# A change to a kernel

A Trainium2 kernel in raw Bass. Each change is traced through the code before it is run; then its result is given, and at the end why.

## The inputs

From the reference program:

~~~python
D_MODEL = 1024
BATCH = 1
SEQ = 256
DEPTH = 2
GRID_W = 64
NA_HEADS = 8
NA_HEAD_DIM = 64
NA_WIDTH = NA_HEADS * NA_HEAD_DIM
NA_WIN_R = 8
NA_WIN_C = 16
DA_HEADS = 4
DA_HEAD_DIM = 64
DA_V_DIM = 2 * DA_HEAD_DIM
DA_WIDTH = DA_HEADS * DA_V_DIM
MIX_WIDTH = NA_WIDTH + DA_WIDTH
IN_COLS = 4 * NA_WIDTH + 4 * DA_WIDTH
Q_BLOCK = 128
T5_BUCKETS = 32
T5_MAX_EXACT = 8
T5_MAX_DIST = 128
NORM_EPS = 1e-6
SUBLN_EPS = 1e-5
N_MEM = 256
N_MIXERS = 3
HEAD_DIM = 64
MIX_HEADS = 12
MIX_WIDTH_2 = MIX_HEADS * HEAD_DIM
XA_HEADS = 4
XA_WIDTH = XA_HEADS * HEAD_DIM
OUT_IN = MIX_WIDTH_2 + XA_WIDTH
ROPE_THETA = 500000.0
ROT_DIM = HEAD_DIM // 4
LN_EPS = 1e-5
RMS_EPS = 1e-6
DEEPNORM_ALPHA = (2.0 * DEPTH) ** 0.25
DEEPNORM_BETA = (8.0 * DEPTH) ** -0.25
NSA_KV_HEADS = 4
NSA_GROUP = MIX_HEADS // NSA_KV_HEADS
NSA_KV_WIDTH = NSA_KV_HEADS * HEAD_DIM
CMP_LEN = 32
CMP_STRIDE = 16
CMP_HIDDEN = 128
SEL_BLOCK = 64
SEL_TOPK = 16
WINDOW = 512
NSA_QBLOCK = 32
MLA_Q_RANK = 256
MLA_V = 64
def setup_inputs(seed=0):
    out = dict(first_inputs(seed))
    for name, value in second_inputs(seed + 1).items():
        if name != "x":
            out[name + "_2"] = value
    return out
def setup_inputs(seed=0):
    import zlib
    import numpy as np
    out = dict(_drawn_inputs(seed))
    spreads = {}
    factors = {'norm_g': 3.612,
     'na_rpb': 4.175,
     'subln_g': 8.0,
     'final_g': 4.54,
     'nsa_cmp_pe_2': 5.167,
     'mla_q_norm_2': 8.0,
     'mla_kv_norm_2': 8.0,
     'moe_b_grp_2': 7.693,
     'moe_b_exp_2': 6.194}
    for name, (base, spread) in spreads.items():
        noise = np.random.default_rng([zlib.crc32(name.encode()), seed]).standard_normal(out[name].shape)
        drawn = base * np.exp(spread * noise) if base else spread * noise
        out[name] = __import__('jax').numpy.asarray(drawn.astype(out[name].dtype))
    for name, factor in factors.items():
        out[name] = (out[name] * factor).astype(out[name].dtype)
    return out
~~~

## The kernel

This version passes the check below. Parts that the changes do not touch are left out, as marked.

~~~python
import math
from contextlib import ExitStack
import concourse.bass as bass
import numpy as np
from concourse import mybir
F32 = mybir.dt.float32
I32 = mybir.dt.int32
ALU = mybir.AluOpType
ACT = mybir.ActivationFunctionType
AX = mybir.AxisListType
P = 128
S = 256
D = 1024
NC = D // P
NEG = -1.0e30
LOW = -3.0e38
DEPTH = 2
ALPHA = (2.0 * DEPTH) ** 0.25
# ... lines 19 to 24 stand in the diff
    def __init__(self, sem):
        self.sem = sem
        self.n = 0
        self.todo = []
        self.known = {}
    def wait(self, *toks):
        for tok in toks:
            for sem, value in tok:
                if self.known.get(id(sem), 0) < value:
                    self.known[id(sem)] = value
                    self.todo.append(lambda e, sem=sem, value=value: e.wait_ge(sem, value))
# ... lines 36 to 49 stand in the diff
class Buf:
    def __init__(self, mem):
        self.ap = mem[tuple(slice(None) for _ in mem.shape)]
        self.free = []
class Ring:
    def __init__(self, bufs):
        self.bufs = bufs
        self.i = 0
    def get(self):
        b = self.bufs[self.i % len(self.bufs)]
        self.i += 1
        return b
def build_program(nc, T, out):
    with ExitStack() as ctx:
        def sb(name, shape, dt=F32):
            return ctx.enter_context(nc.sbuf_tensor(name, shape, dt))
        def sem(name):
            return ctx.enter_context(nc.semaphore(name))
        pe, dve, act, pool, sp = (Queue(sem("s_" + n)) for n in ("pe", "dve", "act", "pool", "sp"))
        banks = [Buf(ctx.enter_context(nc.psum_tensor(f"ps{i}", [P, 512], F32))) for i in range(8)]
        ringA, ringT, ringO = Ring(banks[0:4]), Ring(banks[4:6]), Ring(banks[6:8])
        x = sb("x", [P, 2, D])
# ... lines 72 to 80 stand in the diff
        mv = sb("mv", [P, 2, 2, S])
        gb = sb("gb", [P, 2, D])
        small = sb("small", [P, 1024])
        st = sb("st", [P, 1536])
        ident = sb("ident", [P, P])
        caus = sb("caus", [P, S])
        ringSb = Ring([Buf(sb(f"sb{i}", [P, 2, S])) for i in range(3)])
        ringE = Ring([Buf(sb(f"e{i}", [P, 2, S])) for i in range(4)])
        ringP = Ring([Buf(sb(f"p{i}", [P, 2, S])) for i in range(2)])
        slots = [sb(f"w{i}", [P, 4096]) for i in range(NSLOT)]
        slot_sem = [sem(f"s_w{i}") for i in range(NSLOT)]
        cols = [0]
        def stat(n):
            cols[0] += n
            assert cols[0] <= 1536
            return st[:, cols[0] - n:cols[0]]
        scol = [0]
# ... lines 98 to 102 left out
        def load(pairs, *toks, q=None):
            s = sem(f"s_l{nload[0]}")
            nload[0] += 1
            for dst, src in pairs:
                (q or act).dma(dst, src, s, *toks)
            return [(s, 16 * len(pairs))]
        units = []
        def w_unit(src, c0, n):
            chunks = src.shape[0] // P
            def f(slot):
                return [(slot[:, 0:chunks * n].rearrange("p (c n) -> p c n", n=n),
                         src.rearrange("(c p) n -> p c n", p=P)[:, :, c0:c0 + n])]
            units.append(f)
        def kv_unit(slot):
            v = slot[:, :].rearrange("p (c k j d) -> p c k j d", c=NC, k=4, j=2)
            return [(v[:, c, :, j, :], T["nsa_w_in_2"][0, P * c:P * c + P, 768 + 256 * j:1024 + 256 * j].rearrange("p (k d) -> p k d", k=4))
                    for j in range(2) for c in range(NC)]
        def cmp_unit(slot):
            return [(slot[64 * j:64 * j + 64, :].rearrange("p (l n) -> p l n", l=32),
                     T["nsa_cmp_w1_2"][0, j].rearrange("(l d) n -> d l n", d=64)) for j in range(2)]
        def uq_unit(slot):
            return [(slot[:, 0:2304].rearrange("p (c n) -> p c n", c=2),
                     T["mla_w_uq_2"][0].rearrange("(c p) n -> p c n", p=P)),
                    (slot[:, 2304:3840], T["mla_w_ukv_2"][0])]
        for l in range(DEPTH):
            for u in range(8):
                w_unit(T["w_in"][l], 512 * u, 512)
            for u in range(2):
                w_unit(T["w_out"][l], 512 * u, 512)
        for l in range(DEPTH):
            w_unit(T["mem_w_kv_2"][l], 0, 512)
        for l in range(DEPTH):
            if l == 0:
                for c0, n in ((0, 384), (384, 384), (768, 512), (1280, 512), (1792, 512), (2304, 292)):
                    if c0 == 768:
                        units.append(kv_unit)
                    else:
                        w_unit(T["nsa_w_in_2"][0], c0, n)
                units.append(cmp_unit)
            else:
                w_unit(T["mla_w_in_2"][0], 0, 416)
                w_unit(T["mla_w_in_2"][0], 416, 256)
# ... lines 145 to 154 stand in the diff
        def fetch(u, toks):
            if u < len(units):
                k = u % NSLOT
                for dst, src in units[u](slots[k]):
                    sp.dma(dst, src, slot_sem[k], toks)
                    landed[k] += 16
                ready[u] = [(slot_sem[k], landed[k])]
        def weights(n=None, chunks=NC):
            u = taken[0]
            taken[0] += 1
            w = slots[u % NSLOT]
            if n:
                w = w[:, 0:chunks * n].rearrange("p (c n) -> p c n", n=n)
            return u, w, ready[u]
        def done(u, toks):
            fetch(u + NSLOT, toks)
        def group(pairs, out_ap, *toks):
            pe.wait(*toks)
            for i, (l, r) in enumerate(pairs):
                fn = I(nc.tensor.matmul, out_ap, l, r, start=(i == 0), stop=(i == len(pairs) - 1))
                if i == len(pairs) - 1:
                    return pe.run(fn)
                pe.quiet(fn)
        def flip(out_ap, in_ap):
            k = in_ap.shape[0]
            return I(nc.tensor.transpose, out_ap, in_ap, ident[0:k, 0:k])
        turn = [0]
        def evac(out_ap, in_ap, *toks, scale=None, eng=None):
            turn[0] += 1
            if eng is None:
                eng = act if turn[0] % 2 else dve
            if eng is act:
                return act.run(I(nc.scalar.activation, out_ap, in_ap, ACT.Copy, scale=1.0 if scale is None else scale), *toks)
            if scale is None:
                return dve.run(I(nc.vector.tensor_copy, out_ap, in_ap), *toks)
            return dve.run(I(nc.vector.tensor_scalar, out_ap, in_ap, scale, None, ALU.mult), *toks)
        def flip_all(src, dst, nch, *toks, gain=None):
            got = []
            for c2 in range(0, nch, 2):
                n = min(2, nch - c2)
                b = ringT.get()
                pe.wait(b.free, *toks)
                for i in range(n):
                    for t in range(2):
                        fn = flip(b.ap[:, (i * 2 + t) * P:(i * 2 + t + 1) * P], src[:, t, (c2 + i) * P:(c2 + i + 1) * P])
                        if i == n - 1 and t == 1:
                            tok = pe.run(fn)
                        else:
                            pe.quiet(fn)
                if gain is None:
                    b.free = evac(dst[:, c2:c2 + n, :], b.ap[:, 0:n * S].rearrange("p (c s) -> p c s", c=n), tok)
# ... lines 206 to 209 left out
                got = got + b.free
# ... lines 211 to 255 left out
        oneh.free = t1
        scr = nc.dram_tensor("t5_scratch", (P, 2048), F32, kind="Internal").ap()
        t_y = load([(scr, u5)], t_u5)
# ... lines 259 to 280 left out
        def attention(jobs):
            def scores(j):
                j["E"], j["sum"], j["tE"] = [], [], []
                for q, k in j["parts"]:
                    b = ringA.get()
                    bs = b.ap.rearrange("p (t k) -> p t k", t=2)
                    pe.wait(b.free, *j["toks"])
                    for t in range(2):
                        n = P if j["causal"] and t == 0 else S
                        fn = I(nc.tensor.matmul, bs[:, t, 0:n], q(t), k[:, 0:n], start=True, stop=True)
                        tok = pe.run(fn) if t else pe.quiet(fn)
                    mx, nm, sm = stat2("mx"), stat2("nm"), stat2("sm")
                    if j["bias"]:
                        z = ringSb.get()
                        src = z.ap
# ... lines 296 to 301 left out
                    else:
                        z = b
                        src = bs
# ... lines 305 to 307 left out
                    E = ringE.get()
# ... lines 309 to 318 left out
            def turned(j):
                E = j["E"][0]
# ... lines 321 to 344 left out
                pe.wait(b.free, tE)
                todo = [(0, 0), (0, 1), (1, 1)] if j["causal"] else [(0, 0), (0, 1), (1, 0), (1, 1)]
                for i, (kc, t) in enumerate(todo):
                    fn = flip(b.ap[:, (kc * 2 + t) * P:(kc * 2 + t + 1) * P], E.ap[:, t, kc * P:(kc + 1) * P])
                    tok = pe.run(fn) if i == len(todo) - 1 else pe.quiet(fn)
                E.free = tok
                PT = ringP.get()
# ... lines 352 to 359 left out
            def values(j):
                b = ringO.get()
                PT, dv = j["PT"], j["dv"]
                pe.wait(b.free, j["tPT"])
# ... lines 364 to 381 left out
        def cols_T(w, c0, n, rhs, dst, scale, tw, *toks):
            got = []
            for c2 in range(0, n // P, 2):
# ... lines 385 to 390 left out
                got = got + b.free
# ... lines 392 to 405 left out
        def project_out(t_y, add):
            t_T = flip_all(y, hT.ap, NC, t_y, hT.free)
            for half in range(2):
                u, w, tw = weights(512)
# ... lines 410 to 417 left out
        for l in range(DEPTH):
# ... lines 419 to 429 left out
            t_h = flip_all(xn.ap, hT.ap, NC, t1, hT.free, t_const, gain=ng[:, 8 * l:8 * l + 8])
            xn.free = t_h
            t_pr = []
            for a in range(2):
                for i in range(2):
                    u, w, tw = weights(512)
# ... lines 436 to 438 left out
                for i in range(2):
                    u, w, tw = weights(512)
                    if i == 0:
                        got = []
                        act.wait(t_vv)
                        dve.wait(t_vv)
                        tok = rows(w, 0, 512, hT.ap, tw, copy_rows(lambda t: vv[:, t, 512 * a:512 * a + 512], got), t_h)
                        t_pr = t_pr + got
                    else:
# ... lines 448 to 451 left out
                        t_gate = []
# ... lines 453 to 456 left out
            for t in range(2):
                gv = sg[:, t, 512:1024].rearrange("p (h d) -> p h d", h=4)
                t_G = pool.run(I(nc.gpsimd.tensor_tensor,
                    gv, gv, sub[:, 128 * l:128 * l + 128].unsqueeze(1).broadcast_to([P, 4, 128]), ALU.mult), t_gate, t_sub)
            jobs = []
            t_out = []
# ... lines 463 to 504 left out
            def add(t, half, ps, tok):
# ... lines 506 to 512 left out
            t_y = hT.free
        rstd, tok = row_rstd(lambda t: x[:, t, :], D, 1e-6, t_x)
        t_g = load([(gb[:, 0, :], T["final_g"].partition_broadcast(P))], t_out)
# ... lines 516 to 519 left out
        xn.free = tok
# ... lines 521 to 524 left out
        for l in range(DEPTH):
            u, w, tw = weights(512)
            g, _ = cols_T(w, 0, 256, memT, mkT[:, l], None, tw, t_mT)
            got = []
# ... lines 529 to 534 left out
        t1 = load([(pos_i[:, :], T["posT"])])
        t1 = dve.run(I(nc.vector.tensor_copy, posf, pos_i[:, :]), t1)
# ... lines 537 to 548 left out
        for part in range(3):
            c = float(np.float32(rest)) if part == 2 else float(np.floor(rest * 2.0 ** (7 + 11 * part)) / 2.0 ** (7 + 11 * part))
            rest -= c
            t2 = dve.run(I(nc.vector.scalar_tensor_tensor, out=ang, in0=kf, scalar=-c, in1=ang, op0=ALU.mult, op1=ALU.add), t2)
        t2 = dve.run(I(nc.vector.tensor_scalar, ang[:, :, 1, :], ang[:, :, 1, :], math.pi / 2, None, ALU.add), t2)
        t2 = dve.run(I(nc.vector.tensor_scalar, ang, ang, 3.1415925, -3.1415925, ALU.min, ALU.max), t2)
        t_trig = act.run(I(nc.scalar.activation, trig, ang, ACT.Sin), t2)
        def rope(view, heads, half, f0, tmp, tsl, np_, *toks):
            nt = view.shape[1]
            sn = trig[0:np_, tsl, 0, f0:f0 + half].unsqueeze(2).broadcast_to([np_, nt, heads, half])
            cs = trig[0:np_, tsl, 1, f0:f0 + half].unsqueeze(2).broadcast_to([np_, nt, heads, half])
            a, b = view[:, :, :, 0:half], view[:, :, :, half:2 * half]
            n = nt * heads * half
            tm = [tmp[0:np_, i * n:(i + 1) * n].rearrange("p (t h d) -> p t h d", t=nt, h=heads) for i in range(4)]
            for t in range(nt):
                for o, i0, i1 in ((0, a, cs), (1, b, sn), (2, a, sn), (3, b, cs)):
                    tok = dve.run(I(nc.vector.tensor_tensor, tm[o][:, t], i0[:, t], i1[:, t], ALU.mult), t_trig, *toks)
            for t in range(nt):
                dve.run(I(nc.vector.tensor_tensor, a[:, t], tm[0][:, t], tm[1][:, t], ALU.subtract), tok)
                tok2 = dve.run(I(nc.vector.tensor_tensor, b[:, t], tm[2][:, t], tm[3][:, t], ALU.add), tok)
            return tok2
        def layer_norm(i, j, t_z, z):
            t_gl = load([(gb[:, 0, :], T["ln_g_2"][i, j].partition_broadcast(P)),
                         (gb[:, 1, :], T["ln_b_2"][i, j].partition_broadcast(P))], gb_free_box[0])
            mv2, rstd = stat(4), stat(2)
            for t in range(2):
                bs = stat(12)
                for h in range(2):
                    tok = dve.run(I(nc.vector.bn_stats, bs[:, 6 * h:6 * h + 6], z[:, t, 512 * h:512 * h + 512]), t_z)
                tok = dve.run(I(nc.vector.bn_aggr, mv2[:, 2 * t:2 * t + 2], bs), tok)
            tok = rsqrt(rstd, mv2[:, 1:4:2], 1.0, 1e-5, tok)
            got = []
            for t in range(2):
                tk = dve.run(I(nc.vector.tensor_scalar, z[:, t, :], z[:, t, :], mv2[:, 2 * t:2 * t + 1], rstd[:, t:t + 1],
                                                           ALU.subtract, ALU.mult), tok)
                tk = dve.run(I(nc.vector.tensor_tensor, z[:, t, :], z[:, t, :], gb[:, 0, :], ALU.mult), tk, t_gl)
                got = got + dve.run(I(nc.vector.tensor_tensor, x[:, t, :], z[:, t, :], gb[:, 1, :], ALU.add), tk)
            gb_free_box[0] = got
            return got
        gb_free_box = [gb_free]
        def cross_jobs(l, q_of, t_q, t_ok, t_out):
            jobs = []
            for h in range(4):
                def finish(ps, r, tok, h=h):
                    for t in range(2):
                        c = slice(768 + 64 * h, 832 + 64 * h)
                        tk = dve.run(I(nc.vector.tensor_scalar, y[:, t, c], ps[:, t, :], r.ap[:, t:t + 1], None, ALU.mult), tok, t_ok)
                    r.free = tk
                    t_out.extend(tk)
                    return tk
                o, c = 64 * (h % 2), h // 2
                jobs.append(dict(parts=[(lambda t, o=o, c=c: q_of[o:o + 64, c, t * P:(t + 1) * P], mkT[o:o + 64, l, c, :])],
                                 bias=None, causal=False, scale=1.0, lam=None, v=lambda kc, h=h: mv[:, l, kc, 64 * h:64 * h + 64],
                                 dv=64, toks=[t_q, t_mem], finish=finish))
            return jobs
# ... lines 604 to 620 stand in the diff
                a = W[:, used[0]:used[0] + n]
                used[0] += n
                if len(dims) == 2:
                    return a.rearrange("p (a b) -> p a b", a=dims[0])
                if len(dims) == 3:
                    return a.rearrange("p (a b c) -> p a b c", a=dims[0], b=dims[1])
                return a
            chain = [tok + t_rw + t_const]
            def v(fn):
                chain[0] = dve.run(fn, chain[0])
            lg = tmp(2, 20)
            v(I(nc.vector.tensor_tensor, lg, b.ap[:, 0:40].rearrange("p (t n) -> p t n", t=2),
                                        rb.unsqueeze(1).broadcast_to([P, 2, 20]), ALU.add))
            b.free = chain[0]
            one_to_four = tmp(4)
            for i in range(4):
                v(I(nc.vector.memset, one_to_four[:, i:i + 1], float(4 - i)))
            o4 = one_to_four.unsqueeze(1).broadcast_to([P, 2, 4])
            def softmax4(src):
                m, ee, s, r, p = tmp(2), tmp(2, 4), tmp(2), tmp(2), tmp(2, 4)
                v(I(nc.vector.tensor_reduce, m, src, AX.X, ALU.max))
                v(I(nc.vector.tensor_tensor, ee, src, m.unsqueeze(2).broadcast_to([P, 2, 4]), ALU.subtract))
                chain[0] = act.run(I(nc.scalar.activation, ee, ee, ACT.Exp), chain[0])
                v(I(nc.vector.tensor_reduce, s, ee, AX.X, ALU.add))
                v(I(nc.vector.reciprocal, r, s))
                v(I(nc.vector.tensor_tensor, p, ee, r.unsqueeze(2).broadcast_to([P, 2, 4]), ALU.mult))
                return p
            def first_max(p):
                m, q, k, o = tmp(2), tmp(2, 4), tmp(2), tmp(2, 4)
                v(I(nc.vector.tensor_reduce, m, p, AX.X, ALU.max))
                v(I(nc.vector.tensor_tensor, q, p, m.unsqueeze(2).broadcast_to([P, 2, 4]), ALU.is_equal))
                v(I(nc.vector.tensor_tensor, q, q, o4, ALU.mult))
                v(I(nc.vector.tensor_reduce, k, q, AX.X, ALU.max))
                v(I(nc.vector.tensor_tensor, o, o4, k.unsqueeze(2).broadcast_to([P, 2, 4]), ALU.is_equal))
                return m, o
            pg = softmax4(lg[:, :, 0:4])
            gp, og = first_max(pg)
            sel, le = tmp(2, 16), tmp(2, 4)
            for t in range(2):
                v(I(nc.vector.tensor_tensor, sel[:, t].rearrange("p (g e) -> p g e", g=4),
                                                 lg[:, t, 4:20].rearrange("p (g e) -> p g e", g=4),
                                                 og[:, t].unsqueeze(2).broadcast_to([P, 4, 4]), ALU.mult))
            v(I(nc.vector.tensor_reduce, le, sel.rearrange("p t (g e) -> p t e g", g=4), AX.X, ALU.add))
            pe4 = softmax4(le)
            m1, o1 = first_max(pe4)
            pm = tmp(2, 4)
            v(I(nc.vector.scalar_tensor_tensor, out=pm, in0=o1, scalar=-4.0, in1=pe4, op0=ALU.mult, op1=ALU.add))
            m2, o2 = first_max(pm)
            s12 = tmp(2)
            v(I(nc.vector.tensor_tensor, s12, m1, m2, ALU.add))
            v(I(nc.vector.reciprocal, s12, s12))
            g1, g2 = tmp(2), tmp(2)
            for m, g, o in ((m1, g1, o1), (m2, g2, o2)):
                v(I(nc.vector.tensor_tensor, g, m, s12, ALU.mult))
# ... lines 675 to 753 stand in the diff
            def add(t, half, ps, tok):
                c = slice(512 * half, 512 * half + 512)
                tk = dve.run(I(nc.vector.scalar_tensor_tensor, out=xn.ap[:, t, c], in0=x[:, t, c], scalar=ALPHA, in1=ps,
                                                              op0=ALU.mult, op1=ALU.add), tok, xn.free)
                t_z.extend(tk)
                return tk
            project_out(t_out, add)
            return layer_norm(l, 0, t_z, xn.ap)
        t_T = flip_all(x, hT.ap, NC, t_x, hT.free)
        QN = nat[:, 0:2560].rearrange("p (t n) -> p t n", t=2)
        t_n = []
        act.wait(t_nat)
        dve.wait(t_nat)
        for G in range(2):
            u, w, tw = weights(384)
            def use(t, ps, tok, G=G):
                dst = QN[:, t, 384 * G:384 * G + 384].rearrange("p (i g d) -> p g i d", i=3, g=2)
                tk = evac(dst, ps.rearrange("p (g i d) -> p g i d", g=2, i=3), tok, scale=0.125)
                t_n.extend(tk)
                return tk
            tok = rows(w, 0, 384, hT.ap, tw, use, t_T)
            done(u, tok)
        u, w, tw = weights(512)
        kc = qk[:, 10:16, :].rearrange("p a b -> p (a b)")[:, 0:5 * 272].rearrange("p (h s) -> p h s", h=5)
        t_kc = pool.run(I(nc.gpsimd.memset, kc, 0.0), t_out)
        t_pe = load([(kc[64 * j:64 * j + 64, 4, 0:32], T["cmp_peT"][j]) for j in range(2)], t_kc)
        for h2 in range(2):
            b = ringA.get()
            for i in range(2):
                h = 2 * h2 + i
                tok = group([(w[:, c, P * h:P * h + P], hT.ap[:, c, :]) for c in range(NC)],
                            b.ap[:, i * S:(i + 1) * S], b.free, tw, t_T)
            b.free = evac(kc[:, 2 * h2:2 * h2 + 2, 0:S], b.ap.rearrange("p (h s) -> p h s", h=2), tok, t_kc)
            t_pe = t_pe + b.free
        done(u, tok)
        for k in range(2):
            u, w, tw = weights(512)
            def use(t, ps, tok, k=k):
                tk = evac(QN[:, t, 768 + 256 * k:1024 + 256 * k], ps[:, 0:256], tok, eng=act)
                t_n.extend(tk)
                tk = evac(vv[:, t, 256 * k:256 * k + 256], ps[:, 256:512], tok, tk, eng=act)
                t_n.extend(tk)
                return tk
            tok = rows(w, 0, 512, hT.ap, tw, use, t_T)
            done(u, tok)
        u, w, tw = weights(292)
# ... lines 800 to 804 left out
        tok = rows(w, 0, 36, hT.ap, tw, use, t_T)
        xqT = v5[:, :, :].rearrange("p h m -> p (h m)")[:, 0:512].rearrange("p (c s) -> p c s", c=2)
        t_xq, tok = cols_T(w, 36, 256, hT.ap, xqT, 0.125, tw, t_T, t_out)
        done(u, tok)
        hT.free = tok
        t1 = rope(QN.rearrange("p t (h d) -> p t h d", d=64), 20, 8, 0, xn.ap.rearrange("p a b -> p (a b)"), slice(0, 2), P, t_n, xn.free)
        t_qT = flip_all(QN, qk[:, 0:10, :], 10, t1, t_out)
        xn.free = t_qT
        u, w1, tw = weights()
# ... lines 814 to 833 left out
        b.free = t1 = evac(kcn[0:15, :], b.ap[0:15, 0:256], tok, t_trig, eng=act)
        t1 = rope(kcn[0:15, :].rearrange("p (t h d) -> p t h d", t=1, h=4), 4, 8, 0, sg[:, 1, 512:1024], slice(2, 3), 15, t1)
# ... lines 836 to 839 left out
        b.free = t_kcT = evac(kcT[:, :, 0:15], b.ap[:, 0:32].rearrange("p (c n) -> p c n", c=2)[:, :, 0:15], tok, eng=act)
# ... lines 841 to 854 left out
        b1.free = b2.free = t_v
        def slot_of(h):
            G, r = h // 6, h % 6
# ... lines 858 to 865 left out
        toks = []
        for g2 in range(2):
# ... lines 868 to 910 left out
        xn.free = t_EC + tok2
# ... lines 912 to 934 left out
        t_nat_box[0] = t_qT
        t_x = residual(0, t_out2)
        t_x = moe(0, t_x)
        t_T = flip_all(x, hT.ap, NC, t_x, hT.free)
        cn = sg[:, 0, 160:160 + 832].rearrange("p (t n) -> p t n", t=2)
        t_n = []
        act.wait(t_out2)
        dve.wait(t_out2)
        u, w, tw = weights(416)
        got = []
        tok = rows(w, 0, 416, hT.ap, tw, copy_rows(lambda t: cn[:, t, :], got), t_T, t_trig)
        done(u, tok)
        u, w, tw = weights(256)
        t_xq, tok = cols_T(w, 0, 256, hT.ap, xqT, 0.125, tw, t_T, t_out2)
        done(u, tok)
        hT.free = tok
# ... lines 951 to 960 left out
        t1 = pool.run(I(nc.gpsimd.memset, kr[:, :, 0:64], 0.0), xn.free)
        t1 = t1 + act.run(I(nc.scalar.activation, kr[:, :, 64:96], cn[:, :, 384:416], ACT.Copy), got, xn.free)
        t1 = rope(kr[:, :, 64:96].rearrange("p t (h d) -> p t h d", h=1), 1, 16, 8, xn.ap[:, 0, 128:1024], slice(0, 2), P, t1)
# ... lines 964 to 967 left out
        b.free = t_kr = evac(krT[64:96, :], b.ap[64:96, 0:S], tok, eng=act)
        u, w, tw = weights()
# ... lines 970 to 994 left out
        t1 = rope(QM.rearrange("p t (h d) -> p t h d", d=96)[:, :, :, 64:96], 12, 16, 8, gb.rearrange("p a b -> p (a b)"), slice(0, 2), P, t_qn, gb_free_box[0])
# ... lines 996 to 1004 left out
        xn.free = t_k
        jobs = []
        t_out3 = []
        for h in range(12):
            def finish(ps, r, tok, h=h):
                for t in range(2):
                    c = slice(64 * h, 64 * h + 64)
                    tk = dve.run(I(nc.vector.tensor_scalar, y[:, t, c], ps[:, t, :], r.ap[:, t:t + 1], None, ALU.mult), tok, t_y)
# ... lines 1013 to 1015 left out
            jobs.append(dict(parts=[(lambda t, h=h: qk[0:96, h, t * P:(t + 1) * P], KT(h, 0, 96))], bias=cbias, causal=True,
                             scale=1.0 / math.sqrt(96.0), lam=None, v=lambda kc, h=h: vv[:, kc, 64 * h:64 * h + 64], dv=64,
                             toks=[t_q, t_k], finish=finish))
        jobs += cross_jobs(1, xqT, t_xq, t_y, t_out3)
        attention(jobs)
        hT.free = t_out3
        t_nat_box[0] = t_q
        t_x = residual(1, t_out3)
        t_x = moe(1, t_x)
        s_out = sem("s_out")
        sp.dma(out[0].rearrange("(t p) d -> p t d", p=P), x[:, :, :], s_out, t_x)
        sp.wait([(s_out, 16)])
        block = ctx.enter_context(nc.Block())
        @block.sync
        def _(e):
            sp.emit(e)
        @block.tensor
        def _(e):
            pe.emit(e)
        @block.vector
        def _(e):
            dve.emit(e)
        @block.scalar
        def _(e):
            act.emit(e)
        @block.gpsimd
        def _(e):
            pool.emit(e)
_INS = ["x", "norm_g", "w_in", "lambda_q1", "lambda_k1", "lambda_q2", "lambda_k2", "subln_g", "t5_table", "w_out",
        "final_g", "mem_2", "positions_2", "nsa_w_in_2", "nsa_cmp_pe_2", "nsa_cmp_w1_2", "nsa_cmp_w2_2", "mla_w_in_2",
        "mla_q_norm_2", "mla_w_uq_2", "mla_kv_norm_2", "mla_w_ukv_2", "mem_w_kv_2", "w_out_2", "ln_g_2", "ln_b_2",
        "moe_w_grp_2", "moe_b_grp_2", "moe_w_exp_2", "moe_b_exp_2", "moe_w_gate_2", "moe_w_up_2", "moe_w_down_2"]
def shape_constants():
    c = {}
    c["c_ident"] = np.eye(P, dtype=np.float32)
    q, k = np.arange(P)[:, None], np.arange(P)[None, :]
    c["c_caus"] = np.concatenate([np.zeros((P, P)), np.where(k <= q, 0.0, NEG)], 1).astype(np.float32)
    col = np.arange(64)
    lo = np.clip(col - 8, 0, 48)[:, None]
    ok = (col[None, :] >= lo) & (col[None, :] < lo + 16)
    c["c_na"] = np.tile(np.where(ok, 0.0, NEG), (2, 1)).astype(np.float32)
    end = np.arange(16) * 16 + 31
    tok = (np.arange(2)[None, :] * P + np.arange(P)[:, None])[:, :, None]
    ok = end[None, None, :] <= tok
    c["c_cmadd"] = np.where(ok, 0.0, NEG).astype(np.float32).reshape(P, 32)
# ... lines 1061 to 1066 stand in the diff
    bucket = np.where(a < 8, a, 7 + sum((a >= b).astype(np.int64) for b in (8, 12, 16, 23, 32, 46, 64, 91)))
    bucket = bucket + np.where(rel > 0, 16, 0)
    c["c_onehot"] = (np.arange(32)[:, None] == bucket[None, :]).astype(np.float32)
    return c
def kernel(**inputs):
    import numpy as _np
    import concourse.bacc as _bacc
    from concourse import mybir as _mybir
    from concourse.bass_utils import run_bass_kernel_spmd as _run
    nc = _bacc.Bacc("TRN2", target_bir_lowering=False, num_devices=1)
    data = {n: _np.ascontiguousarray(inputs[n]) for n in _INS}
    rpb = _np.asarray(inputs["na_rpb"])[:, :, 4:11, :]
    data["rpb_pad"] = _np.pad(rpb, ((0, 0), (0, 0), (0, 0), (48, 49)))
    data["norm_gT"] = _np.ascontiguousarray(data.pop("norm_g").reshape(2, NC, P).transpose(2, 0, 1).reshape(P, 2 * NC))
    data["cmp_peT"] = _np.ascontiguousarray(data.pop("nsa_cmp_pe_2")[0].transpose(0, 2, 1))
    data["mla_gT"] = _np.ascontiguousarray(_np.concatenate(
        [data.pop("mla_q_norm_2")[0], data.pop("mla_kv_norm_2")[0]]).reshape(3, P).T)
    pos = data.pop("positions_2")[0]
    ends = _np.pad(pos[31::16], (0, P - 15))
    data["posT"] = _np.ascontiguousarray(_np.stack([pos[0:P], pos[P:S], ends], 1))
    data.update(shape_constants())
    arrays, args = {}, {}
    for n, a in data.items():
        arrays[f"in_{n}"] = a
        args[n] = nc.dram_tensor(f"in_{n}", a.shape, _mybir.dt.from_np(a.dtype), kind="ExternalInput").ap()
    out = nc.dram_tensor("out_0", (1, S, D), F32, kind="ExternalOutput").ap()
# ... lines 1093 to 1095 left out
~~~

## The check

Each version is built for the chip and then run in the instruction-level simulator with its race detector on. The run must end, and the outputs must be finite and agree with the reference within bounds. A version can fail by a data race, a semaphore race, a deadlock, NaN or inf, wrong values, a read of memory that it has not written, or a refusal by the build. The simulator fills memory that was never written with NaN and refuses most reads of bytes that still belong to an earlier tile.

## Change 1, to the kernel above

~~~diff
--- before.py
+++ after.py
@@ -19,6 +19,8 @@
 NSLOT = 5
 MASK_COLS = 64
 E_N = 16
+CAP = 96
+NBLK = -(-S // CAP)
 def I(fn, *args, **kw):
     return lambda: fn(*args, **kw)
 class Queue:
@@ -36,14 +38,38 @@
     def run(self, fn, *toks):
         self.wait(*toks)
         self.n += 1
-        self.todo.append(lambda e: fn().then_inc(self.sem, 1))
-        return [(self.sem, self.n)]
+        sem = self.sem
+        self.todo.append(lambda e: fn().then_inc(sem, 1))
+        return [(sem, self.n)]
     def quiet(self, fn, *toks):
         self.wait(*toks)
         self.todo.append(lambda e: fn())
     def dma(self, dst, src, sem, *toks):
         self.wait(*toks)
         self.todo.append(lambda e: e.dma_start(dst, src).then_inc(sem, 16))
+    def flag(self, ap, most, *toks):
+        box = []
+        self.wait(*toks)
+        self.todo.append(lambda e: box.append(e.value_load(ap, min_val=0, max_val=most)))
+        self.box = box
+    def begin(self, sem):
+        self.outer = (self.todo, self.sem, self.n, dict(self.known))
+        self.todo, self.sem, self.n = [], sem, 0
+    def end(self, limit):
+        if self.n:
+            self.wait([(self.sem, self.n)])
+        body = self.todo
+        self.todo, self.sem, self.n, self.known = self.outer
+        box = self.box
+        def branch(e):
+            with e.If(box[0] > limit):
+                for fn in body:
+                    fn(e)
+        self.todo.append(branch)
+        self.n += 1
+        sem = self.sem
+        self.todo.append(lambda e: e.sem_inc(sem, 1))
+        return [(sem, self.n)]
     def emit(self, eng):
         for fn in self.todo:
             fn(eng)
@@ -72,9 +98,9 @@
         hT = Buf(sb("hT", [P, NC, S]))
         xn = Buf(sb("xn", [P, 2, D]))
         qk = sb("qk", [P, 16, S])
-        vv = sb("vv", [P, 2, D])
+        vy = sb("vy", [P, 4, D])
+        vv, y = vy[:, 0:2, :], vy[:, 2:4, :]
         sg = sb("sg", [P, 2, D])
-        y = sb("y", [P, 2, D])
         nat = sb("nat", [P, 3072])
         v5 = sb("v5", [P, 4, 384])
         mkT = sb("mkT", [P, 2, 2, S])
@@ -145,10 +171,12 @@
                 units.append(uq_unit)
             for u in range(2):
                 w_unit(T["w_out_2"][l], 512 * u, 512)
-            for e in range(E_N):
-                w_unit(T["moe_w_gate_2"][l, e], 0, 512)
-                w_unit(T["moe_w_up_2"][l, e], 0, 512)
-                w_unit(T["moe_w_down_2"][l, e], 0, 1024)
+            for e in range(E_N + 1):
+                if e < E_N:
+                    w_unit(T["moe_w_gate_2"][l, e], 0, 512)
+                    w_unit(T["moe_w_up_2"][l, e], 0, 512)
+                if e:
+                    w_unit(T["moe_w_down_2"][l, e - 1], 0, 1024)
         landed = [0] * NSLOT
         ready = {}
         taken = [0]
@@ -604,17 +632,21 @@
         def cbias(t):
             return caus[:, P:S] if t == 0 else caus[:, :]
         def moe(l, t_x):
-            rw = nat[:, 0:160].rearrange("p (c n) -> p c n", n=20)
-            rb = nat[:, 160:180]
+            tail = v5[:, :, :].rearrange("p h m -> p (h m)")[:, 512:1536]
+            rw = tail[:, 0:160].rearrange("p (c n) -> p c n", n=20)
+            rb = tail[:, 160:180]
+            below, ones, iota = tail[:, 192:320], tail[:, 320:448], tail[:, 448:448 + CAP]
             t_rw = load([(rw[:, :, 0:4], T["moe_w_grp_2"][l].rearrange("(c p) n -> p c n", p=P)),
                          (rw[:, :, 4:20], T["moe_w_exp_2"][l].rearrange("(c p) n -> p c n", p=P)),
                          (rb[:, 0:4], T["moe_b_grp_2"][l].partition_broadcast(P)),
-                         (rb[:, 4:20], T["moe_b_exp_2"][l].partition_broadcast(P))], t_nat_box[0])
+                         (rb[:, 4:20], T["moe_b_exp_2"][l].partition_broadcast(P)),
+                         (below, T["c_below"]), (ones, T["c_ones"]), (iota, T["c_iota"])], t_tail[0])
             t_T = flip_all(x, hT.ap, NC, t_x, hT.free)
             b = ringT.get()
             for t in range(2):
                 tok = group([(hT.ap[:, c, t * P:(t + 1) * P], rw[:, c, :]) for c in range(NC)], b.ap[:, 20 * t:20 * t + 20], b.free, t_rw, t_T)
-            W = nat[:, 192:1024]
+            t_logit = tok
+            W = tail[:, 576:1024]
             used = [0]
             def tmp(*dims):
                 n = int(np.prod(dims))
@@ -675,79 +707,171 @@
                 v(I(nc.vector.tensor_tensor, g, g, gp, ALU.mult))
                 v(I(nc.vector.tensor_tensor, o, o, g.unsqueeze(2).broadcast_to([P, 2, 4]), ALU.mult))
             v(I(nc.vector.tensor_tensor, o1, o1, o2, ALU.add))
-            gate = tmp(2, 16)
-            for t in range(2):
-                v(I(nc.vector.tensor_tensor, gate[:, t].rearrange("p (g e) -> p g e", g=4),
-                                                 og[:, t].unsqueeze(2).broadcast_to([P, 4, 4]),
-                                                 o1[:, t].unsqueeze(1).broadcast_to([P, 4, 4]), ALU.mult))
-            t_gate = chain[0]
-            bg, bu = banks[4], banks[5]
-            tb = Ring([banks[6], banks[7]])
-            acc = banks[0:4]
-            steps = [(e, t) for e in range(E_N) for t in range(2)]
-            ww = {}
-            state = {}
-            def up(i):
-                e, t = steps[i]
-                if t == 0:
-                    ww[e] = [weights(512), weights(512), weights(1024, 4)]
-                (ug, wg, tg), (uu, wu, tu), _ = ww[e]
-                tok_g = group([(hT.ap[:, c, t * P:(t + 1) * P], wg[:, c, :]) for c in range(NC)], bg.ap, bg.free, tg, t_T)
-                hs = ringSb.get()
-                hsf = hs.ap[:, :, :].rearrange("p a b -> p (a b)")
-                bg.free = t_s = act.run(I(nc.scalar.activation, hsf, bg.ap, ACT.Silu), tok_g, hs.free)
-                tok_u = group([(hT.ap[:, c, t * P:(t + 1) * P], wu[:, c, :]) for c in range(NC)], bu.ap, bu.free, tu)
-                hh = ringE.get()
-                hhf = hh.ap[:, :, :].rearrange("p a b -> p (a b)")
-                bu.free = hs.free = t_h = dve.run(I(nc.vector.scalar_tensor_tensor,
-                    out=hhf, in0=hsf, scalar=gate[:, t, e:e + 1], in1=bu.ap, op0=ALU.mult, op1=ALU.mult), tok_u, t_s, t_gate, hh.free)
-                if t == 1:
-                    done(ug, tok_g)
-                    done(uu, tok_u)
-                    hT.free = tok_u
-                state[i] = (hh, hhf, t_h)
-            def down(i):
-                e, t = steps[i]
-                hh, hhf, t_h = state[i]
-                b = tb.get()
-                pe.wait(b.free, t_h)
-                for f in range(4):
-                    fn = flip(b.ap[:, f * P:(f + 1) * P], hhf[:, f * P:(f + 1) * P])
-                    tok = pe.run(fn) if f == 3 else pe.quiet(fn)
-                hh.free = tok
-                PT = ringP.get()
-                pT = PT.ap[:, :, :].rearrange("p a b -> p (a b)")
-                b.free = t_p = evac(pT, b.ap, tok, PT.free)
-                ud, wd, td = ww[e][2]
-                pe.wait(t_p, td)
-                for half in range(2):
-                    a = acc[2 * t + half]
-                    if e == 0:
-                        pe.wait(a.free)
-                    for f in range(4):
-                        fn = I(nc.tensor.matmul,
-                            a.ap, pT[:, f * P:(f + 1) * P], wd[:, f, 512 * half:512 * half + 512],
-                            start=(e == 0 and f == 0), stop=(e == E_N - 1 and f == 3))
-                        tok = pe.run(fn) if (f == 3 and half == 1) else pe.quiet(fn)
-                PT.free = tok
-                if t == 1:
-                    done(ud, tok)
-                return tok
-            for i in range(len(steps) + 1):
-                if i < len(steps):
-                    up(i)
-                if i >= 1:
-                    tok = down(i - 1)
-            t_z = []
-            for t in range(2):
-                for half in range(2):
-                    a = acc[2 * t + half]
-                    c = slice(512 * half, 512 * half + 512)
-                    a.free = dve.run(I(nc.vector.scalar_tensor_tensor,
-                        out=xn.ap[:, t, c], in0=x[:, t, c], scalar=ALPHA, in1=a.ap, op0=ALU.mult, op1=ALU.add), tok, xn.free)
-                    t_z = a.free
-            t_nat_box[0] = t_gate + tok
-            return layer_norm(l, 1, t_z, xn.ap)
+            b = ringT.get()
+            pe.wait(b.free, chain[0])
+            pe.quiet(I(nc.tensor.matmul, b.ap[:, 0:4], below, og[:, 0], start=True, stop=True))
+            tok = group([(ones, og[:, 0]), (below, og[:, 1])], b.ap[:, 4:8])
+            tok = group([(ones, og[:, 0]), (ones, og[:, 1])], b.ap[:, 8:12])
+            rank, place, most = tmp(2, 4), tmp(2), tmp(1)
+            chain[0] = chain[0] + tok
+            v(I(nc.vector.tensor_tensor, rank, b.ap[:, 0:8].rearrange("p (t g) -> p t g", t=2), og, ALU.mult))
+            v(I(nc.vector.tensor_reduce, place, rank, AX.X, ALU.add))
+            v(I(nc.vector.tensor_reduce, most, b.ap[:, 8:12], AX.X, ALU.max))
+            b.free = chain[0]
+            v(I(nc.vector.tensor_copy, count_i[:, :], most))
+            t_route = chain[0]
+            qf = qk[:, :, :].rearrange("p a b -> p (a b)")
+            GS = 4 * CAP
+            Sel = qf[:, 0:2 * GS].rearrange("p (t n) -> p t n", t=2)
+            SelT = qf[0:CAP, 2 * GS:2 * GS + 1024].rearrange("p (g s) -> p g s", g=4)
+            G = qf[:, 2 * GS + 1024:6 * GS + 1024].rearrange("p (e n) -> p e n", e=4)
+            xg = nat[:, 0:NC * GS].rearrange("p (c n) -> p c n", c=NC)
+            z = xn.ap
+            yg2 = [hT.ap[0:CAP, 4 * i:4 * i + 4, :].rearrange("p a b -> p (a b)") for i in range(2)]
+            bgr, bur, byr, bsr = Ring(banks[0:2]), Ring(banks[2:4]), banks[4:6], Ring(banks[6:8])
+            def block(blk, get, put, t_free, t_z):
+                pl = place
+                t1 = t_route
+                if blk:
+                    pl = tmp(2)
+                    t1 = dve.run(I(nc.vector.tensor_scalar, pl, place, -float(CAP * blk), None, ALU.add), t1)
+                for t in range(2):
+                    for g in range(4):
+                        t_sel = dve.run(I(nc.vector.tensor_scalar, Sel[:, t, CAP * g:CAP * g + CAP], iota, pl[:, t:t + 1],
+                                          og[:, t, g:g + 1], ALU.is_equal, ALU.mult), t1, t_free)
+                t_g = []
+                for c in range(NC):
+                    b = bgr.get() if c % 2 else bur.get()
+                    tok = group([(x[:, t, P * c:P * c + P], Sel[:, t, :]) for t in range(2)], b.ap[:, 0:GS], b.free, t_sel)
+                    b.free = evac(xg[:, c, :], b.ap[:, 0:GS], tok, t_free)
+                    t_g = t_g + b.free
+                t_G = []
+                for e in range(4):
+                    b = bgr.get() if e % 2 else bur.get()
+                    tok = group([(o1[:, t, e:e + 1].broadcast_to([P, P]), Sel[:, t, :]) for t in range(2)], b.ap[:, 0:GS], b.free)
+                    b.free = evac(G[:, e, :], b.ap[:, 0:GS], tok)
+                    t_G = t_G + b.free
+                t_ST = []
+                for g2 in range(0, 4, 2):
+                    b = bsr.get()
+                    for g in range(2):
+                        for t in range(2):
+                            tok = pe.run(flip(b.ap[0:CAP, (2 * g + t) * P:(2 * g + t + 1) * P],
+                                              Sel[:, t, CAP * (g2 + g):CAP * (g2 + g) + CAP]), b.free)
+                    b.free = evac(SelT[:, g2:g2 + 2, :], b.ap[0:CAP, :].rearrange("p (g s) -> p g s", g=2), tok)
+                    t_ST = t_ST + b.free
+                state = {}
+                zt = [t_z]
+                def up(i):
+                    g, e = i // 4, i % 4
+                    xs = slice(CAP * g, CAP * g + CAP)
+                    def product(bank, w, tw):
+                        pe.wait(bank.free, tw, t_g)
+                        for f in range(4):
+                            tok = group([(w[:, c, P * f:P * f + P], xg[:, c, xs]) for c in range(NC)],
+                                        bank.ap[:, CAP * f:CAP * f + CAP])
+                        return tok
+                    bg, bu = bgr.get(), bur.get()
+                    ug, wg, tg = get(512)
+                    tok_g = product(bg, wg, tg)
+                    put(ug, tok_g)
+                    hs = ringSb.get()
+                    hsf = hs.ap.rearrange("p a b -> p (a b)")[:, 0:GS]
+                    t_s = act.run(I(nc.scalar.activation, hsf, bg.ap[:, 0:GS], ACT.Silu), tok_g, hs.free)
+                    bg.free = t_s
+                    hv = hsf.rearrange("p (f s) -> p f s", f=4)
+                    t_s = pool.run(I(nc.gpsimd.tensor_tensor, hv, hv, G[:, e, xs].unsqueeze(1).broadcast_to([P, 4, CAP]), ALU.mult), t_s, t_G)
+                    uu, wu, tu = get(512)
+                    tok_u = product(bu, wu, tu)
+                    put(uu, tok_u)
+                    hh = ringE.get()
+                    hhf = hh.ap.rearrange("p a b -> p (a b)")[:, 0:GS]
+                    bu.free = hs.free = dve.run(I(nc.vector.tensor_tensor, hhf, hsf, bu.ap[:, 0:GS], ALU.mult), tok_u, t_s, hh.free)
+                    state[i] = (hh, hhf, hs.free)
+                def down(i):
+                    g, e = i // 4, i % 4
+                    hh, hhf, t_h = state[i]
+                    ud, wd, td = get(1024, 4)
+                    pe.wait(t_h, td)
+                    for half in range(2):
+                        a = byr[half]
+                        if e == 0:
+                            pe.wait(a.free)
+                        for f in range(4):
+                            fn = I(nc.tensor.matmul, a.ap[0:CAP, :], hhf[:, CAP * f:CAP * f + CAP], wd[:, f, 512 * half:512 * half + 512],
+                                   start=(e == 0 and f == 0), stop=(e == 3 and f == 3))
+                            tok = pe.run(fn) if f == 3 else pe.quiet(fn)
+                    hh.free = tok
+                    put(ud, tok)
+                    if e == 3:
+                        yg = yg2[g % 2]
+                        for half in range(2):
+                            t_y = act.run(I(nc.scalar.activation, yg[:, 512 * half:512 * half + 512], byr[half].ap[0:CAP, :], ACT.Copy),
+                                          tok, state.get(("y", g - 2), t_logits))
+                            byr[half].free = t_y
+                        state["yg", g] = t_y
+                def scatter(g):
+                    yg = yg2[g % 2]
+                    got = []
+                    for t in range(2):
+                        for half in range(2):
+                            c = slice(512 * half, 512 * half + 512)
+                            b = bsr.get()
+                            tok = group([(SelT[:, g, P * t:P * t + P], yg[:, c])], b.ap, b.free, t_ST, state["yg", g])
+                            if blk == 0 and g == 0:
+                                b.free = dve.run(I(nc.vector.scalar_tensor_tensor, out=z[:, t, c], in0=x[:, t, c], scalar=ALPHA, in1=b.ap,
+                                                   op0=ALU.mult, op1=ALU.add), tok, zt[0])
+                            else:
+                                b.free = dve.run(I(nc.vector.tensor_tensor, z[:, t, c], b.ap, z[:, t, c], ALU.add), tok, zt[0])
+                            got = got + b.free
+                    state["y", g] = tok
+                    zt[0] = got[-1:]
+                for i in range(E_N + 2):
+                    if i < E_N:
+                        up(i)
+                    if i >= 2 and (i - 2) % 4 == 3:
+                        scatter((i - 2) // 4)
+                    if 1 <= i <= E_N:
+                        down(i - 1)
+                return zt[0] + state["y", 3]
+            t_logits = hT.free = t_logit
+            t_z = block(0, weights, done, t_nat_box[0], xn.free)
+            bufs = banks + ringSb.bufs + ringE.bufs + ringP.bufs
+            before = [b.free for b in bufs]
+            queues = (pe, dve, act, pool, sp)
+            for q, n in zip(queues, ("pe", "dve", "act", "pool", "sp")):
+                q.flag(count_i[0:1, 0:1], S, t_route)
+                q.begin(sem(f"s_{n}{l}"))
+            room = vy[:, :, :].rearrange("p a b -> p (a b)")
+            s_room = sem(f"s_room{l}")
+            state = dict(n=0, free=t_z)
+            order = []
+            for i in range(E_N + 1):
+                if i < E_N:
+                    order += [(T["moe_w_gate_2"][l, i], 512), (T["moe_w_up_2"][l, i], 512)]
+                if i:
+                    order.append((T["moe_w_down_2"][l, i - 1], 1024))
+            def get(n, chunks=NC):
+                src, cols = order[state["n"] % len(order)]
+                state["n"] += 1
+                w = room.rearrange("p (c n) -> p c n", n=n)
+                sp.dma(w, src.rearrange("(c p) n -> p c n", p=P), s_room, state["free"])
+                return None, w, [(s_room, 16 * state["n"])]
+            def put(u, toks):
+                state["free"] = toks
+            for blk in range(1, NBLK):
+                t_z2 = block(blk, get, put, t_z if blk == 1 else t_z2, t_z if blk == 1 else t_z2)
+            t_past = []
+            for q in queues:
+                t_past = t_past + q.end(CAP)
+            for b, f in zip(bufs, before):
+                b.free = f + t_past
+            t_z = t_z + t_past
+            hT.free = t_z
+            t_nat_box[0] = t_tail[0] = t_z
+            return layer_norm(l, 1, t_z, z)
+        t_tail = [t_out]
+        count_i = ctx.enter_context(nc.sbuf_tensor("count_i", [P, 1], I32))
         t_nat_box = [t_nat]
         def residual(l, t_out):
             t_z = []
@@ -1061,6 +1185,9 @@
     c["c_cmone"] = ok.astype(np.float32).reshape(P, 32)
     i8 = np.float32(500000.0) ** (-np.arange(0, 16, 2, dtype=np.float32) / np.float32(16))
     i16 = np.float32(10000.0) ** (-np.arange(0, 32, 2, dtype=np.float32) / np.float32(32))
+    c["c_below"] = (q < k).astype(np.float32)
+    c["c_ones"] = np.ones((P, P), np.float32)
+    c["c_iota"] = np.tile(np.arange(CAP, dtype=np.float32), (P, 1))
     c["c_inv"] = np.tile(np.concatenate([i8, i16])[None, :], (P, 1)).astype(np.float32)
     rel = np.arange(512) - 255
     a = np.abs(rel)
~~~

### Trace

1. Hunks in order.
   - `CAP = 96`, `NBLK = -(-256 // 96) = 3`.
   - `Queue.run` binds `sem` early. `flag`, `begin` and `end` add a register load, a conditional body and a `sem_inc`.
   - `vv` and `y` become halves of `vy`.
   - The MoE weight units are reordered so that down(e-1) follows up(e).
   - Router data moves from `nat` to `v5` columns 512 to 1535, with `c_below`, `c_ones` and `c_iota`.
   - The dense expert loop becomes a gather per group through `Sel`, `SelT`, `G`, `xg` and `yg2`, on banks 0-3 (up), 4-5 (down) and 6-7 (scatter). Blocks 1 and 2 sit under an `If`.
   - `count_i` is new, and there are three new constants.

2. Space, per partition in bytes. x, hT and xn 24576; qk 16384; vy 16384; sg 8192; nat 12288; v5 6144; mkT and mv 8192; gb 8192; small 4096; st 6144; ident and caus 1536; ringSb, ringE and ringP 18432; slots 81920. The sum is 212480. The Trainium skill's SBUF page gives about 208 KiB usable. `vy` equals the old pair, and `count_i` adds 4 bytes before any rounding. It fits in the about 350 left, unless a left-out line allocates much, and the old code already carried any such line.

3. Sub-buffer extents. `GS = 384`. `xg` takes 8*384 = 3072, all of `nat`. `Sel` takes qf 0:768, `SelT` 768:1792, `G` 1792:3328, out of 4096. Tail: iota 448:544, W 576:1024, which is 448 columns. The `tmp` calls: 44, then 22+20, 40, 22+20, 8+20, 2+4, 11, then 2 per extra block, 217 in all. No overlap.

4. Weight order. Units: gate0, up0, gate1, up1, down0, ..., gate15, up15, down14, down15. The loop: i=0 takes gate0 and up0; i=1 takes gate1, up1, then down(0); i=16 takes only down(15); i=17 takes nothing. These match. `order` in the conditional part is built the same way, 48 entries, indexed modulo 48. Each `put` or `done` follows its take at once, so slot u+5 is always fetched before it is asked for. In `room`, one buffer, the SP queue waits `state["free"]` before each DMA: `t_z` at the first, afterwards the last reader's PE token. Both shapes, 8 by 512 and 4 by 1024, fill 4096.

5. Are ranks right? `below[q,k]` is q<k. As the stationary operand it gives output m the sum over q<m. Tile 1 adds `ones` times og of tile 0. Multiplying by `og` and reducing gives the exclusive rank inside the token's group. `Sel = (iota == place) * og` is a one-hot, and later blocks subtract 96 and 192. Ranks 0 to 255 fall within 288. The gate: `o1` already holds g1 and g2 times the group probability, and the matmul over a broadcast `o1` column puts the gate of each slot on all 128 partitions. Its zero step is inside the column-step range that the skill's TensorE page gives for fast weight load, and nothing there forbids it. The values agree with the old `gate`.

6. Product path. `w[:, c, P*f:...]` is the stationary operand, `xg` [128,96] moves, the output is columns 96f:96f+96 of one bank. Four groups run one after the other in the bank; each start clears bits only, and closed groups keep their data. Silu on ACT, gate on Pool over SBUF only, and the DVE product has one PSUM input. Down uses `hhf` [128,96] as stationary, output `[0:96, 512]`, accumulating over e=0..3. At e=0 `pe.wait(a.free)` covers the logits and routing use of banks 4 and 5, since both `b.free` are set to `chain[0]`.

7. Scatter timing. Scatter fires at i=5, 9, 13, 17 for g=0..3. down(3) at i=4 wrote `yg2[0]`. At i=12 group 2 rewrites `yg2[0]` under `("y",0)`, set at i=5; at i=16 group 3 uses `("y",1)`, set at i=9. For g<2 the default `t_logits` covers the last hT reader. In block 1, could g=0 overwrite yg still read by block 0? `t_free` there holds `state["y", 3]`, a PE token that `t_sel` waits on, and the activation follows a PE token after that. Ordered.
   z: the first write takes `x*ALPHA + psum` under `xn.free`; later ones wait `zt[0]`, the preceding group's last DVE token. No lost update.

8. Reuse of qk, nat and v5. Sel waits `t_route`, which descends from x, from `residual`, from all finishes, hence after the score matmuls that read qk. xg also waits on Sel's result. The tail load waits only `t_out` in moe(0), so a use of v5 columns 512 on in lines 814 to 854 would matter; most of those lines are left out, and the printed use, `xqT`, stops at 512. For moe(1) `t_tail[0] = t_z` with `t_past` covers tail readers.

9. Conditional mechanics. `flag` waits `t_route`, which covers the `count_i` copy, on all five queues. The count is at most 256, within `max_val`. All queues branch on the same value, so the bodies meet each other. `begin` saves a copy of `known` and `end` restores it, so waits made inside are not credited on the untaken path. Body tokens escape only through `b.free`, which is reset to `before + t_past`, and through `hT.free`, set to outer tokens. `end` waits for the body's own count before leaving, except on SP, whose DMAs are all awaited by PE through `s_room`. No deadlock on either path.

10. The outer `sem_inc(sem, 1)` is the sharp place. Suppose PE's last scatter matmul carries count N, and the branch is not taken. PE then runs load, compare and `sem_inc`, with no wait on N. The skill's PSUM page says sequencer-only semaphore operations may fire before earlier engine work completes. DVE's wait `s_pe >= N` could then be met by the plain increment. Anyone waiting for N+1 is safe, since that count needs every increment. Whether the builder's `sem_inc` waits for the engine is not visible in the printed lines, nor is how the detector treats two increments issued by one engine. The register load and compare give some time, not an order. This stays an open risk for C.

11. `count_i` is rewritten in moe(1). DVE waited `t_z` with `t_past` from all queues in `layer_norm(0,1)`, and those increments follow the register loads. Closed. The frees of ringSb, ringE, ringP and all eight banks are likewise renewed. `c_below` uses q and k before any printed rebinding, and `data.update(shape_constants())` feeds T.

12. Weighing. Arithmetic, extents, ring order and the two branch paths hold on the printed lines. The most probable fault is the engine-side `sem_inc` with earlier increments in flight, case C, followed by an unseen v5 use. The riskiest new access is the reuse of qk and nat across the conditional blocks, closed by `t_free` and by `b.free = f + t_past`. The forecast leans to a pass.

Verdict before the run: it passes the check (chance of passing: 66 in 100).

### Result

The version failed with a semaphore race.

~~~text
SemaphoreRace: Pool (I-14454) increments semaphore 103:s_pool from 66 to 67 and is not ordered after DVE (I-11967)'s wait for it >= 65, which can be met by Pool (I-14370) (incremented it to 65) and also by this update: on hardware the wait may pass after either.
~~~

## Trying a fix

Step 10 found this. Pool's 66 to 67 is likely `end`'s plain `sem_inc`; nothing orders it after I-14370's increment to 65, so DVE's wait for >= 65 is ambiguous. Every queue must await its own outer count first; `begin` serves all five, on both paths.

~~~diff
--- before.py
+++ after.py
@@ -54,4 +54,5 @@
         self.box = box
     def begin(self, sem):
+        self.wait([(self.sem, self.n)])
         self.outer = (self.todo, self.sem, self.n, dict(self.known))
         self.todo, self.sem, self.n = [], sem, 0
~~~

Each queue now waits, ahead of its branch, until all its earlier outer increments have landed, so the later `sem_inc` is ordered after every increment that a wait counted. The wait depends only on work issued before it in the same queue, adds no cycle, and is rightly kept in `known` on both paths. SP has count 0 in moe(0), and `wait` then adds nothing. The left risk is a hidden race in the conditional blocks or left-out uses of v5; a pass is likelier. Chance of passing: 77 in 100.

The patched version passed the check.

The pass confirms that no semaphore race is reported once each outer count is awaited; it was not run on a chip. The patch cures the fault. "Every queue must await its own outer count" is too wide: SP's printed outer increments are plain `sem_inc` calls, already in order. With the wait in `begin`, a taken body cannot overlap its own queue's earlier counted work; a wait after `branch` in `end` would leave that overlap.

## Why change 1 failed

The deciding rule is from the Trainium skill's PSUM page: the sequencer waits only for dispatch of earlier engine instructions, so a sequencer-only increment can fire before they complete. Before the change, the printed queue counts rose only through `run`, on engine instructions of one queue, which complete in order. A chip could be harmed, DVE multiplying `hsf` before Pool has gated it, though the branch and register load may hide it.

The trace in hindsight. Step 10 found the place, `self.todo.append(lambda e: e.sem_inc(sem, 1))`, and described the early increment correctly for PE. It then called the matter not visible and kept it as an open risk, though it had just cited the page whose rule settles it: dispatch, not completion. Step 12 set that risk below a pass.

What was not done was to carry the case to Pool and count. In block 0 the last outer Pool increments belong to `up(14)` and `up(15)`. DVE waits for each through `t_s`, and neither `flag`, which waits only `t_route`, nor `branch` waits for them. The wait in `end` before the restore, `self.wait([(self.sem, self.n)])`, is met only on the taken path. The patched version awaits the outer count in `begin`, which serves both paths.

Step 10's remark that a waiter for N+1 is safe holds. It does not help a waiter for N or less, which is the one the message names. The byte total in step 2 and the 217 columns in step 3 recount correctly.

To carry over. Where a change adds a sequencer-only increment to a semaphore that engine instructions also increment, check, for each wait for at least a count below the new one, that the increment is ordered after that wait or after the increments that the wait counted. A wait of the issuing queue for its own latest count, placed before the increment, is one way to do it; program order and an intervening branch do not supply that order.
